# A change to a kernel

A Trainium2 kernel in Tile. Each change is traced through the code before it is run; then its result is given, and at the end why.

## The inputs

From the reference program:

~~~python
D_MODEL = 1024
BATCH = 1
SEQ = 512
DEPTH = 1
DEC_BATCH = 8
DEC_SEQ = 8
PAST_LEN = 4096
PAGE_SIZE = 128
P_DIM = 256
H_A = 4
DH_A = 64
E_A = 2 * DH_A
H_R = 4
K_R = 128
V_R = 128
HGRN_CHUNK = 32
Q_BLOCK = 128
N_GROUPS = 4
EXPERTS_PER_GROUP = 4
N_EXPERTS = N_GROUPS * EXPERTS_PER_GROUP
TOP_K = 2
D_EXPERT = 256
ROPE_THETA = 10000.0
EPS = 1e-6
NEG_INF = -1e30
ATT_WIDTH = H_A * E_A
REC_WIDTH = H_R * V_R
IN_WIDTHS = (2 * H_A * DH_A, 2 * H_A * DH_A, H_A * E_A, H_R * K_R, H_R * K_R, H_R * V_R, H_R * V_R, D_MODEL, D_MODEL)
D_IN = sum(IN_WIDTHS)
kernel_name = 'diffattn_hgrn2_hmoe_hybrid_step'
~~~

The reference program's inputs, by name, type and shape:

~~~text
x_prompt: float32 [1, 512, 1024]
x_sample: float32 [8, 8, 1024]
p_prompt: float32 [1, 1, 512, 256]
p_sample: float32 [1, 8, 8, 256]
cache_k: float32 [1, 320, 128, 4, 2, 64]
cache_v: float32 [1, 320, 128, 4, 128]
state_hgrn: float32 [1, 8, 4, 128, 128]
page_table: int32 [8, 32]
g_mix: float32 [1, 1024]
w_in: float32 [1, 1024, 5632]
lam: float32 [1, 4, 64]
g_subln: float32 [1, 128]
lb_param: float32 [2, 512]
g_rec: float32 [1, 128]
w_branch_a: float32 [1, 512, 1024]
w_branch_r: float32 [1, 512, 1024]
w_out: float32 [1, 1024, 1024]
g_ffn: float32 [1, 1024]
w_route_group: float32 [1, 1024, 4]
b_route_group: float32 [1, 4]
w_route_expert: float32 [1, 1024, 16]
b_route_expert: float32 [1, 16]
w_exp_gate: float32 [1, 16, 1024, 256]
w_exp_up: float32 [1, 16, 1024, 256]
w_exp_down: float32 [1, 16, 256, 1024]
g_ple: float32 [1, 1024]
w_ple_gate: float32 [1, 1024, 1024]
w_ple: float32 [1, 256, 1024]
g_final: float32 [1024]
~~~

## The kernel

This version passes the check below. Parts that the changes do not touch are left out, as marked.

~~~python
from collections import defaultdict
from contextlib import ExitStack
import numpy as np
import concourse.bass as bass
import concourse.tile as tile
from concourse import mybir
F32 = mybir.dt.float32
F32R = mybir.dt.float32r
BF = mybir.dt.bfloat16
I32 = mybir.dt.int32
AF = mybir.ActivationFunctionType
ALU = mybir.AluOpType
AX = mybir.AxisListType
PSUM = bass.MemoryType.PSUM
D = 1024
SEQ = 512
NB = 8
T = 8
NT = SEQ + NB * T
HALF = NT // 2
# ... lines 21 to 23 left out
H = 4
# ... lines 25 to 29 left out
NE = 16
DE = 256
MAXOV = 8
# ... lines 33 to 85 left out
CAPS = {"F": 21, "G": 2}
NMR = 12
# ... lines 88 to 113 left out
    for tl in range(NE):
        r += [wkey(tl) + (0,), wkey(tl) + (1,)] + ([wkey(tl - 1) + (2,)] if tl else [])
    return r + [wkey(NE - 1) + (2,)] + [wkey(NE) + (c,) for c in range(3)] + [("pg", c) for c in range(4)]
MORDER = _morder()
class Event:
    def __init__(self):
        self.t = None
class Lane:
    def __init__(self, gen, prio, t=0.0):
        self.gen, self.prio, self.t, self.wait, self.done, self.eng = gen, prio, t, None, Event(), None
# ... lines 124 to 162 left out
class Kern:
    def __init__(self, tc, a, o):
# ... lines 165 to 168 left out
        nc.raw = r
        self.dma = Engine(self, None, None)
        nc.tensor = self.pe = Engine(self, r.tensor, _cost_pe)
        nc.vector = Engine(self, r.vector, _cost_dve)
        nc.scalar = Engine(self, r.scalar, _cost_act)
# ... lines 174 to 180 stand in the diff
        self.lanes.append(l)
        return l.done
    def run_lanes(self, until=None):
        while self.lanes if until is None else any(e.t is None for e in until):
            ok = [l for l in self.lanes if self.can(l)]
            if not ok:
                raise RuntimeError(f"lanes stuck: {[(l.gen.__name__, l.wait) for l in self.lanes]} {self.used}")
            now = [l for l in ok if l.t <= self.pe.clk]
            if now:
                l = min(now, key=lambda x: x.prio)
            else:
                l = min(ok, key=lambda x: x.t)
                self.pe.clk = l.t
            self.lane = l
            try:
                w = next(l.gen)
                l.wait = w
            except StopIteration:
                l.done.t = l.t
                self.lanes.remove(l)
            self.lane = None
    def can(self, l):
        w = l.wait
        if w is None:
            return True
        if isinstance(w, Event):
            if w.t is None:
                return False
# ... lines 209 to 215 stand in the diff
        self.used[tag] -= n
        assert self.used[tag] >= 0
    def take(self, tag):
        self.used[tag] += 1
        assert self.used[tag] <= self.cap[tag], tag
# ... lines 221 to 232 stand in the diff
        self.n += 1
        return pool.tile(list(shape), dt, name=f"{tag}_{self.n}", tag=tag)
    def small(self, shape, dt=F32, tag="sm"):
        self.n += 1
        w = int(np.prod(shape[1:]))
        return self.pS.tile(list(shape), dt, name=f"{tag}_{self.n}", tag=f"{tag}{w}", bufs=8 if tag == "sm" and w <= 16 else 4 if tag == "oh" else 1 if tag in ("al", "w", "wx", "d") else 2)
# ... lines 239 to 241 left out
    def aside(self, f):
        t, eng = self.lane.t, self.lane.eng
        f()
        e, self.lane.t, self.lane.eng = self.lane.t + 0.2, t, eng
        return e
    def split(self, hi, lo, src):
        self.nc.scalar.copy(hi, src)
        self.nc.vector.tensor_tensor(lo, src, hi.bitcast(F32), op=ALU.subtract)
    def rstd(self, ss, n, shape):
        nc = self.nc
        self.n += 1
        w = int(np.prod(shape[1:]))
        x, ti, y, tm = (self.pS.tile(list(shape), d, name=f"{t}_{self.n}", tag=f"{t}{w}", bufs=4)
# ... lines 255 to 260 left out
        for _ in range(3):
# ... lines 262 to 291 left out
    def setup_rest(self):
# ... lines 293 to 306 left out
        one = self.small([128, 1])
# ... lines 308 to 414 left out
    def issue_w(self, j):
        i, c = j // 2, slice(j % 2 * 512, j % 2 * 512 + 512)
        raw = self.tl("raw", [128, 512])
# ... lines 418 to 431 left out
    def lane_wsplit(self):
        for i in range(60):
            yield self.wrev[2 * i]
            kind, j = CHUNKS[i]
            if kind != "out" or j not in (4, 5):
                yield ("hi", 1)
                yield ("lo", 1)
                hi, lo = self.tl("hi", [128, 1024], F32R), self.tl("lo", [128, 1024], F32R)
            else:
                yield self.midev
                yield ("Hy", 2)
                hi, lo = self.tl("Hy", [128, 1024], F32R), self.tl("Hy", [128, 1024], F32R)
            self.wsp.append((hi, lo))
            for c in range(2):
                yield self.wrev[2 * i + c]
                sl = slice(c * 512, c * 512 + 512)
# ... lines 448 to 450 left out
    def in_proj(self, i):
        nc = self.nc
        sl = [slice(0, HALF), slice(HALF, NT)]
        c = CH_AT["in", i]
        yield self.wev[2 * c]
        hi, lo = (x.rearrange("p (k c) -> p k c", k=8) for x in self.wsp[c])
# ... lines 457 to 503 left out
    def lane_main(self):
        for i in range(44):
            yield from self.in_proj(i)
        self.free("H", 8)
        self.set(self.inev)
        yield from self.branches()
        yield from self.out_second()
    def lane_gates(self):
        yield self.gatego
        for b in (1, 0):
            for m in range(8):
                yield ("F", 4 if self.midev.t is None else 1 + 2 * (1 - b))
                g = self.f()
                i = IN_AT["gg" if b else "ga", m]
                yield self.gsev[i]
                self.gev[b, m].t = self.aside(lambda: self.nc.gpsimd.dma_start(g, self.g_d[i]))
                self.gt[b, m] = g
# ... lines 521 to 542 left out
    def lane_qkv(self):
# ... lines 544 to 549 left out
        rp = self.t(self.pR, [128, 256], F32, "pgt")
# ... lines 551 to 588 left out
    def lane_attn(self):
# ... lines 590 to 596 left out
        for h in range(4):
            yield self.hev[h]
            for qb in range(4):
# ... lines 600 to 609 left out
                for c in range(2):
# ... lines 611 to 613 left out
                    nc.vector.reduce_max(mx, s[:, :n], axis=AX.X)
# ... lines 615 to 623 left out
                self.pc.append(pc[0])
                self.set(self.pev[4 * h + qb])
    def lane_mid(self, waits, st):
# ... lines 627 to 641 stand in the diff
        qz = [self.tl("raw2", [128, 2, NB, 32]) for _ in range(2)]
        for x in qz:
# ... lines 644 to 660 left out
        st = self.stn = self.t(self.pR, [128, 2 * NB], F32, "pnst")
        nc.vector.reduce_max(st[:, :NB], sv, axis=AX.X)
        nc.vector.tensor_tensor(sv, sv, st[:, :NB, None].to_broadcast([128, NB, T]), op=ALU.subtract)
# ... lines 664 to 686 left out
    def lane_scores(self):
        nc = self.nc
        self.sm = [self.t(self.pR, [128, 5], F32, f"stm{i}") for i in range(2)]
        self.sl = [self.t(self.pR, [128, 5], F32, f"stl{i}") for i in range(2)]
# ... lines 691 to 697 left out
        for u in range(4 * NB):
# ... lines 699 to 705 left out
            sc = self.tl("sc", [128, 4, 128])
# ... lines 707 to 760 left out
    def lane_batches(self):
        yield self.newev
        yield self.setev
        for b in range(NB):
            yield self.accev[b]
            yield from self.finish_batch(b)
            self.set(self.finev[b])
    def finish_batch(self, b):
        nc = self.nc
        ob = self.ob[b]
        on = self.small([128, 128])
        bm = self.small([64, 128])
        sm, sl = self.sm[b % 2], self.sl[b % 2]
        xm, xt = self.xm, self.small([128, 32])
# ... lines 775 to 796 left out
        nc.vector.scalar_tensor_tensor(w, al, 1.0, sl, op0=ALU.mult, op1=ALU.mult, accum_out=dr)
# ... lines 798 to 835 left out
        self.at = [self.t(self.pR, [128, 128], F32, f"at{i}") for i in range(2)]
# ... lines 837 to 841 left out
    def split_y(self, b, h):
        yield ("H", 1)
        hl = self.tl("H", [128, 2, NT], F32R)
        y = self.y[b, h]
        if b:
            self.split(hl[:, 0], hl[:, 1], y)
        else:
            self.split(hl[:, 0, :SEQ], hl[:, 1, :SEQ], y[:, :SEQ])
            self.split(hl[:, 0, SEQ:], hl[:, 1, SEQ:], self.yas[:, h])
        self.free("F")
        self.ysp[b, h] = hl
        self.set(self.yev[b, h])
    def branches(self):
        nc = self.nc
        sl = [slice(0, HALF), slice(HALF, NT)]
        self.mg = []
        bank = 0
        for b in (1, 0):
            for m in range(8):
                i = CH_AT["br", (1 - b) * 4 + m // 2]
                yield self.wev[2 * i + 1]
                hi, lo = (x.rearrange("p (m k c) -> p m k c", m=2, k=4)[:, m % 2] for x in self.wsp[i])
# ... lines 864 to 870 stand in the diff
                    for k in range(4):
                        yield self.yev[b, k]
                        yh, yl = self.ysp[b, k][:, 0], self.ysp[b, k][:, 1]
                        nc.tensor.matmul(ps[:, :HALF], hi[:, k], yh[:, sl[n]], start=k == 0, stop=False)
                        nc.tensor.matmul(ps[:, :HALF], hi[:, k], yl[:, sl[n]], start=False, stop=False)
                        nc.tensor.matmul(ps[:, :HALF], lo[:, k], yh[:, sl[n]], start=False, stop=k == 3)
                    self.aside(lambda: nc.vector.scalar_tensor_tensor(g[:, sl[n]], g[:, sl[n]], 1.0, ps[:, :HALF], op0=ALU.add, op1=ALU.mult))
                    self.free(tag)
                if m % 2:
                    self.free("hi")
                    self.free("lo")
                if b == 0:
                    yield ("F", 2)
                    h, l = self.f(F32R), self.f(F32R)
                    def merge():
                        nc.gpsimd.tensor_tensor(g, g, gr, op=ALU.add)
                        nc.scalar.activation(h, g, AF.Copy, scale=0.5)
                        nc.vector.scalar_tensor_tensor(l, g, 0.5, h.bitcast(F32), op0=ALU.mult, op1=ALU.subtract)
                    e = self.aside(merge)
                    self.free("F", 2)
                    self.mg.append((h, l))
                    self.mgev[m].t = e
                self.set(self.brev[8 * (1 - b) + m])
            self.free("H", 4)
    def rows_setup(self):
        nc, a = self.nc, self.a
        W = self.tt
# ... lines 898 to 912 left out
        nc.vector.tensor_scalar(self.thr, self.cb("iota16")[:, 1:5], 128.0, None, op0=ALU.mult)
        self.tidx = W("tidx", 2, 5)
# ... lines 915 to 921 stand in the diff
        return e
    def lane_route(self, i):
        nc = self.nc
        t0, n = TOK[i]
        for j in range(2):
            yield self.xev1[2 * i + j]
            lg = self.lg[:n, i]
            yield ("F", 1)
            x1 = self.x1[i]
            xs = x1[:n, j * 512:j * 512 + 512]
            hT = self.f(w=512)
            self.aside(lambda: nc.scalar.activation(hT[:n], xs, AF.Square, accum_out=self.ssq[:n, i, j:j + 1]))
            yield ("aux", 1)
            p = self.tl("aux", (128, 4, 128))
            for k in range(4):
                nc.tensor.transpose(p[:, k, :n], xs[:, k * 128:k * 128 + 128], self.cb("ident")[:n, :n])
            nc.scalar.copy(hT.rearrange("p (k t) -> p k t", k=4)[:, :, :n], p[:, :, :n])
            self.free("aux")
            if j:
                def rstd():
                    ss = self.ssq[:n, i, 0:1]
                    nc.vector.tensor_tensor(ss, ss, self.ssq[:n, i, 1:2], op=ALU.add)
                    self.rr[i] = yield from self.rstd(ss, D, [n, 1])
                er = self.spawn(rstd(), self.lane.prio)
# ... lines 946 to 954 left out
            self.free("F")
        yield er
# ... lines 957 to 975 stand in the diff
                yield from self.mload(key, a["w_gu"][e, c] if c < 2 else a["w_dn"][e])
            elif key[2] == 0:
                yield self.ovev
                yield from self.lane_further(0)
        for c in range(4):
# ... lines 981 to 1011 stand in the diff
            self.set(self.xgev[tl])
            self.lane.t -= 1.5
    def lane_mt(self, tiles):
        nc = self.nc
        for tl in tiles:
            yield self.xgev[tl]
            yield ("xs", 1)
            x = self.xg[tl]
            xs = self.tl("xs", [128, 2, 8, 128], F32R)
            for g in range(2):
                yield ("tp", 1)
                p = self.tl("tp", (128, 4, 128))
                for k in range(4):
                    c0 = (4 * g + k) * 128
# ... lines 1026 to 1032 stand in the diff
        nc = self.nc
        for tl in tiles:
            w = wkey(tl)
            yield self.xsev[tl]
            yield ("gu", 1)
            xs = self.xs[tl]
            ps = self.tl("gu", [128, 512])
            for k in range(8):
                if k % 4 == 0:
                    yield self.mwev[w + (k // 4,)]
                elif k % 2 == 0:
                    yield
                wh, wl = (x[:, (k % 4) * 512:(k % 4) * 512 + 512] for x in self.mw[w + (k // 4,)])
                nc.tensor.matmul(ps, xs[:, 0, k], wh, start=k == 0, stop=False)
# ... lines 1047 to 1053 stand in the diff
            def act():
                nc.scalar.activation(hid[:, 0], ps[:, :DE], AF.Tanh, scale=0.5)
                nc.vector.scalar_tensor_tensor(hid[:, 0], hid[:, 0], 1.0, ps[:, :DE], op0=ALU.add, op1=ALU.mult)
                nc.vector.scalar_tensor_tensor(hid[:, 1], hid[:, 0], 0.5, ps[:, DE:], op0=ALU.mult, op1=ALU.mult)
            t = self.aside(act)
            self.free("gu")
            self.hid[tl] = hid
            self.hidev[tl].t = t
    def lane_dn(self, tiles):
        nc = self.nc
        for tl in tiles:
            w = wkey(tl) + (2,)
            yield self.hidev[tl]
            yield ("tp", 1)
            hid = self.hid[tl][:, 1]
            p = self.tl("tp", (128, 2, 128))
            for k in range(2):
                nc.tensor.transpose(p[:, k], hid[:, k * 128:k * 128 + 128], self.cb("ident"))
            yield ("hs", 1)
            hs = self.tl("hs", [128, 2, 2, 128], F32R)
            self.split(hs[:, 0], hs[:, 1], p)
            self.free("tp")
            self.free("hd")
            yield self.mwev[w]
            yield ("Yo", 1)
            y = self.tl("Yo", [128, D])
            for c in range(2):
                yield ("dn", 1)
                ps = self.tl("dn", [128, 512])
                for k in range(2):
                    wh, wl = (x[:, k * 1024 + c * 512:k * 1024 + c * 512 + 512] for x in self.mw[w])
                    nc.tensor.matmul(ps, hs[:, 0, k], wh, start=k == 0, stop=False)
                    nc.tensor.matmul(ps, hs[:, 0, k], wl, start=False, stop=False)
# ... lines 1087 to 1093 stand in the diff
            self.lane.t = t0
            self.free("Yo")
        self.lane.t = t
    def moe_lanes(self, tiles, x=True):
        if x:
            self.spawn(self.lane_mx(tiles), 1)
        self.spawn(self.lane_mt(tiles), 2)
        self.spawn(self.lane_gu(tiles), 4)
        return self.spawn(self.lane_dn(tiles), 3)
    def lane_further(self, j):
        a = self.a
        e = self.nc.raw.values_load(self.ovx[0:1, j:j + 1], engines=[mybir.EngineType.SP], min_val=0, max_val=NE - 1)
        for c in range(3):
            src = a["w_gu"][bass.ds(e, 1), c] if c < 2 else a["w_dn"][bass.ds(e, 1)]
            yield from self.mload(("f", j, c), src.rearrange("o p n -> (o p) n"))
    def run(self):
        tc, nc = self.tc, self.nc
        EV = lambda n: [Event() for _ in range(n)]
        self.pools = {}
# ... lines 1113 to 1121 stand in the diff
        self.gsev, self.gev, self.gt = EV(44), {(b, m): Event() for b in range(2) for m in range(8)}, {}
        self.yev, self.ysp = {(b, h): Event() for b in range(2) for h in range(4)}, {}
        self.grow, self.x1, self.routed, self.rr = {}, [], 0, {}
# ... lines 1125 to 1130 stand in the diff
            one = lambda st, name, **k: st.enter_context(tc.tile_pool(name=name, bufs=1, **k))
            self.pK, self.pS = one(ctx, "pK"), one(ctx, "pS")
            dram = one(ctx, "dr", space=bass.MemoryType.DRAM)
            self.hf_d = dram.tile([NT, D], F32, name="hf_d")
            self.g_d = dram.tile([44, 128, NT], F32, name="g_d")
            self.y_d = dram.tile([NTL * 128, D], F32, name="y_d")
            self.pool(ctx, "pH", {"H": 8}, side="right")
# ... lines 1138 to 1178 stand in the diff
        nc = self.nc
        for h in range(4):
            ss = self.small([128, 4], F32, "pss")
            for qb in range(4):
# ... lines 1183 to 1194 left out
                self.used["p0"] -= 1
                nc.scalar.copy(pts[:, :n], pt[:, :qb + 1].rearrange("p k t -> p (k t)"))
                self.free("aux")
                yield ("aux", 1)
                po = self.tl("aux", (128, 128))
# ... lines 1200 to 1202 left out
                def end():
# ... lines 1204 to 1276 left out
    def lane_hblocks(self):
        nc = self.nc
        for h in range(4):
# ... lines 1280 to 1288 left out
            for blk in range(4):
# ... lines 1290 to 1300 left out
                st = []
# ... lines 1302 to 1312 left out
                po = self.tl("aux", [128, 128])
# ... lines 1314 to 1369 left out
            r = yield from self.rstd(ss, E, [128, 5])
# ... lines 1371 to 1377 left out
                nc.tensor.transpose(p1[:, i * 128:i * 128 + 128], y[:, i * 128:i * 128 + 128], self.cb("ident"))
            nc.tensor.transpose(p2, ys[:64], self.cb("ident")[:64, :64])
# ... lines 1380 to 1387 stand in the diff
            if self.held == 0 and h < 3:
                self.sure["hgrn"] = 3
    def tt(self, tag, *shape, dt=F32):
        return self.t(self.pT, [128, *shape], dt, tag)
    def lane_dispatch(self):
        nc, W = self.nc, self.tt
        V = nc.vector
        for e in self.lgev:
# ... lines 1396 to 1399 left out
        def argmax(v, oh, tag):
            m, eq, ix = W(tag, 5), W("eq", 5, 4), W("ix", 5)
            V.reduce_max(m, v, axis=AX.X)
            V.tensor_tensor(eq, v, bc(m[:, :, None], 5, 4), op=ALU.is_ge)
            V.scalar_tensor_tensor(eq, eq, -64.0, bc(self.io64[:, None, :], 5, 4), op0=ALU.mult, op1=ALU.add)
            V.tensor_reduce(ix, eq, axis=AX.X, op=ALU.min)
# ... lines 1406 to 1448 left out
        self.slots = self.t(self.pK, [128, NTL], I32, "slots")
        lo = W("lo", 16)
# ... lines 1451 to 1458 left out
        cnt, nov, inc, ovb, z16 = (W(t, 16) for t in ("cnt", "nov", "inc", "ovb", "z16"))
# ... lines 1460 to 1462 left out
        V.tensor_scalar(nov, cnt, 129.0, None, op0=ALU.is_ge)
        for k in range(2, 5):
            V.scalar_tensor_tensor(nov, cnt, 128.0 * k + 1, nov, op0=ALU.is_ge, op1=ALU.add)
        V.tensor_tensor_scan(inc, z16, nov, 0.0, op0=ALU.mult, op1=ALU.add)
        V.tensor_tensor(ovb, inc, nov, op=ALU.subtract)
# ... lines 1468 to 1475 left out
        self.ovx = self.t(self.pK, [128, MAXOV + 1], I32, "ovx")
# ... lines 1477 to 1489 left out
        po = self.tl("aux", (128, 2 * MAXOV))
# ... lines 1491 to 1494 left out
        V.scalar_tensor_tensor(self.slots[:, 16:], po[:, MAXOV:], 128.0, lo2, op0=ALU.mult, op1=ALU.add)
        self.free("aux")
        self.set(self.slev2)
        yield
        V.tensor_tensor(R.rearrange("p c i e -> p (c i) e"), ohf, bc(io16[:, None, :], 10, 16), op=ALU.mult)
        V.reduce_sum(ex, R.rearrange("p c i e -> p (c i) e"), axis=AX.X)
        V.scalar_tensor_tensor(x, ex, 16.0, o, op0=ALU.subtract, op1=ALU.subtract)
# ... lines 1502 to 1507 left out
        V.tensor_tensor(eg, lg[:, :, 0:4], bc(gm[:, :, None], 5, 4), op=ALU.subtract)
        V.tensor_tensor(d, v2, v1, op=ALU.subtract)
# ... lines 1510 to 1512 left out
        V.reduce_sum(se, eg, axis=AX.X)
        V.scalar_tensor_tensor(se, d, 1.0, se, op0=ALU.add, op1=ALU.mult)
        V.reciprocal(wt[:, :, 0], se)
        V.tensor_tensor(wt[:, :, 1], wt[:, :, 0], d, op=ALU.mult)
# ... lines 1517 to 1536 stand in the diff
            for c in range(2):
                nc.gpsimd.indirect_dma_start(out=y[c][:n], out_offset=None, in_=self.y_d,
# ... lines 1539 to 1545 stand in the diff
            for c in range(2):
                nc.vector.scalar_tensor_tensor(x[:n, s], ys[i][c][:n, s], self.wt[:n, i, c:c + 1], x[:n, s], op0=ALU.mult, op1=ALU.add)
            nc.scalar.activation(ys[i][1][:n, s], x[:n, s], AF.Square, accum_out=ss[i][:, h:h + 1])
        def turn(i, h):
            n = TOK[i][1]
            if h == 0:
                xs[i] = self.tl("xs", [128, 2, 8, 128], F32R)
            p = self.tl("tp", (128, 4, 128))
# ... lines 1554 to 1556 left out
            nc.scalar.copy(xs[i][:, 0, 4 * h:4 * h + 4, :n], p[:, :, :n])
            return p
        def low(i, h, p):
            n, g = TOK[i][1], slice(4 * h, 4 * h + 4)
            nc.vector.tensor_tensor(xs[i][:, 1, g, :n], p[:, :, :n], xs[i][:, 0, g, :n].bitcast(F32), op=ALU.subtract)
            self.free("tp")
        def mul(i, j, k0, k1):
            n = TOK[i][1]
            if k0 == 0:
                ps[i, j] = self.tl("gu", [128, 512])
# ... lines 1567 to 1638 left out
        ple(4, 1)
        mixed([last(4)], [])
# ... lines 1641 to 1659 stand in the diff
            self.nc.vector.tensor_tensor(
                q[:, :, a].rearrange("p x (t c) -> p x t c", c=2),
                self.qrep.rearrange("p h d n -> p (h d) n")[:, :, b * T:b * T + T, None].to_broadcast([128, 8, T, 2]),
# ... lines 1663 to 1669 stand in the diff
        for j in range(1, MAXOV):
            r0 = (NE + j) * 128
            nc.gpsimd.dma_start(self.y_d[r0:r0 + 128, :].rearrange("p (a n) -> p a n", a=2), z[:, None, :].to_broadcast([128, 2, 512]))
        self.free("F")
    def lane_x1(self):
        nc = self.nc
        yield self.yev[0, 3]
        for i, (t0, n) in enumerate(TOK):
            yield ("H", 1)
# ... lines 1679 to 1686 stand in the diff
        self.xev1[2 * i + j].t = self.aside(lambda: self.nc.vector.tensor_tensor(xs, xs, ps[:n], op=ALU.add))
    def out_mul(self, i, j, k, ps):
# ... lines 1689 to 1691 left out
        for m, w, st, sp in ((mh, wh, k == 0, False), (mh, wl, False, False), (ml, wh, False, k == 7)):
            self.nc.tensor.matmul(ps[:n], m[:, t0:t0 + n], w, start=st, stop=sp)
    def lane_out(self):
        yield self.midev
        tags = ("acc", "sc", "aux", "aux", "aux")
        ps = []
        for t in tags:
            yield (t, 1)
            ps.append(self.tl(t, [128, 512]))
        for c in range(4):
            yield self.wev[2 * CH_AT["out", c] + 1]
            for k in (2 * c, 2 * c + 1):
                yield self.mgev[k]
            for i in range(5):
                for k in (2 * c, 2 * c + 1):
                    self.out_mul(i, 0, k, ps[i])
                if c == 3:
                    yield self.x1ev[i]
                    self.out_add(i, 0, ps[i])
                    self.free(tags[i])
                yield
            self.free("hi")
            self.free("lo")
        self.set(self.outev)
    def out_second(self):
        yield self.outev
        for i in range(5):
            yield ("in", 1)
            ps = self.tl("in", [128, 512])
            for k in range(8):
                if i == 0:
                    yield self.wev[2 * CH_AT["out", 4 + k // 2] + 1]
                elif k % 2 == 0:
# ... lines 1725 to 1728 left out
        self.free("Hy", 4)
        self.free("hi", 2)
        self.free("lo", 2)
# ... lines 1732 to 1746 stand in the diff
            for s in (slice(0, 512), slice(512, D)):
# ... lines 1748 to 1764 stand in the diff
                for k in range(2):
                    nc.tensor.matmul(p[:n], ps[:, 0, k, :n], hi[k][:, sl], start=k == 0, stop=False)
                    nc.tensor.matmul(p[:n], ps[:, 0, k, :n], lo[k][:, sl], start=False, stop=False)
                    nc.tensor.matmul(p[:n], ps[:, 1, k, :n], hi[k][:, sl], start=False, stop=k == 1)
                self.aside(lambda: nc.scalar.copy(o[:n, sl], p[:n]))
                self.free("in")
            self.free("F")
# ... lines 1772 to 1777 stand in the diff
    part = lambda w: f(w.reshape(-1, 128, w.shape[-1]).transpose(1, 0, 2))
    r = {}
    xt = np.concatenate([x["x_prompt"].reshape(SEQ, D), x["x_sample"].reshape(NB * T, D)], 0)
    r["xtok"] = f(xt)
    r["xT"] = part(xt.T)
    p = np.concatenate([x["p_prompt"].reshape(SEQ, -1), x["p_sample"].reshape(NB * T, -1)], 0)
    r["pT"] = part(p.T)
    w = x["w_in"][0].reshape(8, 128, -1)
    r["w_in"] = f(np.stack([w[:, :, c:c + 128].transpose(1, 0, 2).reshape(128, 1024) for c in IN_COLS]))
    kc = x["cache_k"][0].reshape(-1, 32, 4, H, 2, 2, 32)
# ... lines 1788 to 1796 left out
    wr = np.concatenate([x["w_route_group"][0], x["w_route_expert"][0], np.zeros((D, 12), np.float32)], 1)
# ... lines 1798 to 1802 left out
    gu = np.concatenate([x["w_exp_gate"][0], x["w_exp_up"][0]], -1)
# ... lines 1804 to 1831 left out
~~~

## The check

Each version is built for the chip and then run in the instruction-level simulator with its race detector on. The run must end, and the outputs must be finite and agree with the reference within bounds. A version can fail by a data race, a semaphore race, a deadlock, NaN or inf, wrong values, a read of memory that it has not written, or a refusal by the build. The simulator fills memory that was never written with NaN and refuses most reads of bytes that still belong to an earlier tile. Tile gives a tile its slot at its first write; tiles of one tag take their slots in the order in which the code first writes them, while other ready work may be reordered; a deadlock over slots is found when the kernel is built. The race detector takes semaphore waits and drains, with what follows from them, as order. Queue order serves between TensorE's matmuls and transposes, except in the row-tile case below; on another engine it does not order a compute instruction's write after an earlier compute instruction's read, whatever the distance. It also counts as data races, when nothing orders them, two engines on one PSUM bank and 32-partition quadrant, reads included; two matmuls from different row tiles of one tiling mode into one bank and quadrant; and two Pool instructions in which different Q7 cores both read or both write the same 16 partitions, the cores being counted from each operand's start partition. A wait on an engine's compute instruction covers its earlier compute instructions. Most reads of SBUF or PSUM bytes last written under another tensor's name are refused, padding included.

## Change 1, to the kernel above

~~~diff
--- before.py
+++ after.py
@@ -174,7 +174,7 @@
         nc.gpsimd = Engine(self, r.gpsimd, lambda *x: 1.0)
         nc.sync = Engine(self, r.sync, lambda *x: 0.1)
         self.lanes, self.lane = [], None
-        self.cap, self.used = {}, {}
+        self.cap, self.used, self.bufs = {}, {}, {}
         self.sure, self.held = {"qkv": 2, "attn": 5, "hgrn": 3}, 0
     def spawn(self, gen, prio):
         l = Lane(gen, prio, self.lane.t if self.lane else 0.0)
@@ -209,7 +209,17 @@
             l.t = max(l.t, w.t)
             l.wait = None
             return True
+        if callable(w):
+            return w() is not None
         return self.used[w[0]] + (w[1]() if callable(w[1]) else w[1]) <= self.cap[w[0]]
+    def pick(self, tag, n=1, keep=lambda: 0):
+        def f():
+            for t in (tag, tag + "o"):
+                if (t == tag + "o" if self.inner else t == tag or self.fev.t is not None):
+                    if self.used[t] + n + (keep() if t == tag else 0) <= self.cap[t]:
+                        return t
+            return None
+        return f
     def set(self, ev):
         ev.t = self.lane.t
     def free(self, tag, n=1):
@@ -221,12 +231,12 @@
     def pool(self, st, name, tags, **kw):
         p = st.enter_context(self.tc.tile_pool(name=name, bufs=1, **kw))
         for k, v in tags.items():
-            self.cap[k], self.used[k] = v, 0
+            self.cap[k], self.used[k], self.bufs[k] = v, 0, v
             self.pools[k] = p
     def tl(self, tag, shape, dt=F32):
         self.n += 1
         self.take(tag)
-        return self.pools[tag].tile(list(shape), dt, name=f"{tag}_{self.n}", tag=tag, bufs=self.cap[tag])
+        return self.pools[tag].tile(list(shape), dt, name=f"{tag}_{self.n}", tag=tag, bufs=self.bufs[tag])
     def f(self, dt=F32, w=NT):
         return self.tl("F", [128, w], dt)
     def t(self, pool, shape, dt=F32, tag=None):
@@ -627,15 +637,14 @@
         for w in waits:
             yield w
         st.close()
-        self.pool(self.c1, "pB", {"Hy": 4})
-        self.pT = self.c1.enter_context(self.tc.tile_pool(name="pT", bufs=1))
+        self.pool(self.ca, "pB", {"Hy": 4})
         self.pool(self.ctx, "pP", {"po": 2}, side="right")
-        self.pool(self.ctx, "pX", {"mr": NMR}, side="right")
+        self.pool(self.ctx, "pX", {"mr": NMR - 2, "mro": 2}, side="right")
+        self.pT = self.c1.enter_context(self.tc.tile_pool(name="pT", bufs=1, side="right"))
         self.set(self.midev)
+        for h in range(4):
+            yield from self.split_y(0, h)
         self.rows_setup()
-        for b in (1, 0):
-            for h in range(4):
-                yield from self.split_y(b, h)
     def new_tokens(self):
         nc = self.nc
         yield ("raw2", 2)
@@ -864,7 +873,7 @@
                 yield self.gev[b, m]
                 g, gr = self.gt[b, m], self.gt[1, m]
                 for n in range(2):
-                    tag = ("in", "in", "sc")[bank % 3]
+                    tag = "in" if self.midev.t is None else ("in", "in", "sc")[bank % 3]
                     bank += 1
                     yield (tag, 1)
                     ps = self.tl(tag, [128, 512])
@@ -915,7 +924,7 @@
         nc.vector.tensor_copy(self.tidx, self.cb("iota16")[:, None, :5].to_broadcast([128, 2, 5]))
         self.lg, self.ssq = W("lg", 5, 32), W("ssq", 5, 2)
         nc.vector.memset(self.lg[64:, 4], 0.0)
-    def grow_load(self, i, tag="H"):
+    def grow_load(self, i, tag="mr"):
         g = self.tl(tag, [128, D])
         e = self.aside(lambda: self.nc.sync.dma_start(g, self.a["grows"][i:i + 1, :].to_broadcast([128, D])))
         self.grow[i] = g
@@ -957,19 +966,21 @@
         r = self.rr[i]
         nc.vector.scalar_tensor_tensor(lg, lg, r, self.brow[:n], op0=ALU.mult, op1=ALU.add)
         self.set(self.lgev[i])
-        yield ("H", 1)
-        hf = self.tl("H", [128, D])
+        yield ("mr", 1)
+        hf = self.tl("mr", [128, D])
         def end():
             nc.vector.scalar_tensor_tensor(hf[:n], x1[:n], r, self.grow[0][:n], op0=ALU.mult, op1=ALU.mult)
             nc.sync.dma_start(self.hf_d[t0:t0 + n, :], hf[:n])
         self.aside(end)
-        self.free("H")
+        self.free("mr")
         self.routed += 1
         if self.routed == 5:
-            self.free("H")
+            self.free("mr")
+            self.mres = 0
     def lane_mdma(self):
         a = self.a
         yield self.plev
+        yield self.brev[3]
         for key in MORDER[:-4]:
             if key[0] == "e":
                 _, e, c = key
@@ -981,31 +992,40 @@
             yield from self.mload(("pg", c), a["w_pg"][c])
     def lane_msplit(self, keys):
         nc = self.nc
+        yield self.gapev
         for key in keys:
             yield self.mrev[key + (0,)]
-            yield ("mw", 2)
-            hi, lo = self.tl("mw", [128, 2048], F32R), self.tl("mw", [128, 2048], F32R)
+            w = self.pick("mw", 2)
+            yield w
+            tag = self.mwt[key] = w()
+            hi, lo = self.tl(tag, [128, 2048], F32R), self.tl(tag, [128, 2048], F32R)
             for c in range(2):
                 yield self.mrev[key + (c,)]
                 sl = slice(c * 1024, c * 1024 + 1024)
-                raw = self.mraw[key + (c,)]
+                raw, tag = self.mraw[key + (c,)]
                 if key[0] == "pg":
                     g = self.smalls[:, SM["g_ple"][0] + 2 * key[1] + c:][:, 0:1]
                     nc.scalar.activation(hi[:, sl], raw, AF.Copy, scale=g)
                     nc.vector.scalar_tensor_tensor(lo[:, sl], raw, g, hi[:, sl].bitcast(F32), op0=ALU.mult, op1=ALU.subtract)
+                elif self.slev.t is None:
+                    nc.scalar.copy(hi[:, sl], raw)
+                    nc.gpsimd.tensor_tensor(lo[:, sl], raw, hi[:, sl].bitcast(F32), op=ALU.subtract)
                 else:
                     self.split(hi[:, sl], lo[:, sl], raw)
-                self.free("mr")
+                self.free(tag)
             self.mw[key] = (hi, lo)
             self.set(self.mwev[key])
     def lane_mx(self, tiles):
         nc = self.nc
+        yield self.gapev
         yield self.slev
         for tl in tiles:
             if tl == NE:
                 yield self.slev2
-            yield ("X", 1)
-            x = self.tl("X", [128, D])
+            w = self.pick("X")
+            yield w
+            tag = self.xt[tl] = w()
+            x = self.tl(tag, [128, D])
             nc.gpsimd.indirect_dma_start(out=x, out_offset=None, in_=self.hf_d,
                                          in_offset=bass.IndirectOffsetOnAxis(ap=self.slots[:, tl:tl + 1], axis=0))
             self.xg[tl] = x
@@ -1026,7 +1046,7 @@
                     nc.tensor.transpose(p[:, k], x[:, c0:c0 + 128], self.cb("ident"))
                 self.split(xs[:, 0, 4 * g:4 * g + 4], xs[:, 1, 4 * g:4 * g + 4], p)
                 self.free("tp")
-            self.free("X")
+            self.free(self.xt[tl])
             self.xs[tl] = xs
             self.set(self.xsev[tl])
     def lane_gu(self, tiles):
@@ -1047,7 +1067,7 @@
                 nc.tensor.matmul(ps, xs[:, 0, k], wl, start=False, stop=False)
                 nc.tensor.matmul(ps, xs[:, 1, k], wh, start=False, stop=k == 7)
                 if k % 4 == 3:
-                    self.free("mw", 2)
+                    self.free(self.mwt[w + (k // 4,)], 2)
             self.free("xs")
             yield ("hd", 1)
             hid = self.tl("hd", [128, 2, DE])
@@ -1087,7 +1107,7 @@
                     nc.tensor.matmul(ps, hs[:, 1, k], wh, start=False, stop=k == 1)
                 t = self.aside(lambda: (nc.scalar.copy if c else nc.vector.tensor_copy)(y[:, c * 512:c * 512 + 512], ps))
                 self.free("dn")
-            self.free("mw", 2)
+            self.free(self.mwt[w], 2)
             self.free("hs")
             t0, self.lane.t = self.lane.t, t
             t = self.aside(lambda: nc.gpsimd.dma_start(self.y_d[tl * 128:tl * 128 + 128, :], y))
@@ -1113,9 +1133,9 @@
         self.go, self.kvgo, self.rbev, self.qev, self.newev, self.slev, self.slev2, self.ovev, self.kvend = EV(9)
         self.xev, self.wrev, self.wev, self.zev, self.kev, self.vev = EV(8), EV(120), EV(120), EV(44), EV(128), EV(64)
         self.xev1, self.hev, self.accev, self.finev, self.ptev = EV(10), EV(4), EV(NB), EV(NB), EV(4 * NB)
-        self.cbev, self.midev, self.setev, self.inev, self.gatego, self.outev, self.plev = EV(7)
-        self.mgev, self.brev, self.x1ev, self.mn = EV(8), EV(16), EV(5), 0
-        self.lgev = EV(5)
+        self.cbev, self.midev, self.setev, self.inev, self.gatego, self.outev, self.plev, self.gapev = EV(8)
+        self.mgev, self.brev, self.x1ev, self.yrev, self.mres = EV(8), EV(16), EV(5), EV(4), 3
+        self.lgev, self.fev, self.inner, self.mwt, self.xt = EV(5), Event(), False, {}, {}
         self.qbd = {}
         self.pev, self.pc, self.hpev, self.hp, self.y = EV(16), [], EV(4), {}, {}
         self.wraw, self.wsp, self.z, self.ks, self.vs_ = [], [], {}, [], []
@@ -1125,6 +1145,7 @@
         self.mrev, self.mwev = defaultdict(Event), defaultdict(Event)
         self.mraw, self.mw, self.xg, self.xs, self.hid, self.pw = {}, {}, {}, {}, {}, []
         self.xgev, self.xsev, self.hidev = EV(NTL), EV(NTL), EV(NTL)
+        tiles = list(range(NE + 1))
         with ExitStack() as ctx:
             self.ctx = ctx
             ctx.enter_context(tc.manual_schedule())
@@ -1138,41 +1159,38 @@
             with ExitStack() as c1:
                 self.c1 = c1
                 self.pool(c1, "psA", {"in": 2, "sc": 2, "acc": 1, "aux": 3}, space=PSUM)
-                self.pJ = one(c1, "pJ")
-                self.pool(c1, "pA", {**CAPS, "raw": 3, "hi": 2, "lo": 2})
-                ck = ExitStack()
+                self.ca, ck = ExitStack(), ExitStack()
+                self.pJ = one(self.ca, "pJ")
+                self.pool(self.ca, "pA", {**CAPS, "raw": 3, "hi": 2, "lo": 2})
                 self.pR, self.pQ = one(ck, "pR"), one(ck, "pQ")
                 self.pool(ck, "pKV", {"K": 5, "V": 3, "P": 1, "pt": 2, "ob": 2, "raw2": 3, "S": 5})
-                ends, alls = [], []
+                mid, gap, alls = [self.inev], [], []
                 lanes = [(self.lane_start(), 0), (self.lane_wdma(), 0), (self.lane_kv(), 0), (self.lane_setup(), 0),
                          (self.lane_wsplit(), 0), (self.lane_scores(), 1), (self.lane_values(), 1),
-                         (self.lane_batches(), 1), (self.lane_dispatch(), 0), *((self.lane_route(i), 0) for i in range(5)),
+                         (self.lane_batches(), 1), (self.lane_dispatch(), 0), *((self.lane_route(i), 2) for i in range(5)),
                          (self.lane_qkv(), 1), (self.lane_attn(), 1), (self.lane_pv(), 1), (self.lane_hprep(), 1),
-                         (self.lane_hblocks(), 1), (self.lane_gates(), 0), (self.lane_x1(), 0), (self.lane_main(), 0),
-                         (self.lane_out(), 0), (self.lane_zero(), 0), (self.lane_ple(), 0)]
+                         (self.lane_hblocks(), 1), (self.lane_yr(), 0), (self.lane_gates(), 0), (self.lane_x1(), 0),
+                         (self.lane_main(), 2), (self.lane_out(), 0), (self.lane_zero(), 2), (self.lane_ple(), 2)]
                 for k, (g, w) in enumerate(lanes):
                     e = self.spawn(g, k)
                     alls.append(e)
                     if w:
-                        ends.append(e)
-                alls.append(self.spawn(self.lane_mid(ends + [self.inev], ck), 8))
+                        (None, mid, gap)[w].append(e)
+                alls.append(self.spawn(self.lane_mid(mid, ck), 8))
+                alls.append(self.spawn(self.lane_gap(gap), 8))
                 self.spawn(self.lane_mdma(), 0)
+                self.spawn(self.lane_msplit(MORDER), 50)
+                self.spawn(self.lane_mx(tiles), 1)
                 self.run_lanes(alls)
-            with ExitStack() as c2:
-                self.c2 = c2
-                self.pool(c2, "psB", {"tp": 2, "gu": 2, "dn": 4}, space=PSUM)
-                self.pool(c2, "pXg", {"X": 2})
-                tiles = list(range(NE + 1))
-                self.spawn(self.lane_mx(tiles), 1)
-                self.run_lanes(self.xgev[:2])
-                self.further()
-                self.pool(c2, "pM", {"mw": 8, "xs": 2})
-                c3 = ExitStack()
-                self.pool(c3, "pN", {"hd": 2, "hs": 2, "Yo": 2})
-                self.spawn(self.lane_msplit(MORDER), 0)
-                moe = self.moe_lanes(tiles, False)
-                self.spawn(self.lane_tail(moe, c3), 0)
-                self.run_lanes()
+            self.pool(ctx, "psB", {"tp": 2, "gu": 2, "dn": 4}, space=PSUM)
+            self.pool(ctx, "pN", {"hd": 2, "hs": 2, "Yo": 2})
+            self.run_lanes(self.xgev[:1])
+            self.further()
+            for l in self.lanes:
+                l.prio = min(l.prio, 1)
+            moe = self.moe_lanes(tiles, False)
+            self.spawn(self.lane_tail(moe), 0)
+            self.run_lanes()
     def more(self, n, who=None):
         return ("F", lambda: n + sum(v for k, v in self.sure.items() if k != who))
     def lane_pv(self):
@@ -1380,8 +1398,8 @@
             def end():
                 nc.vector.scalar_tensor_tensor(z[:, :SEQ], p1, self.hgrec, z[:, :SEQ], op0=ALU.mult, op1=ALU.mult)
                 nc.vector.scalar_tensor_tensor(z[:, SEQ:], p2, self.hgrec, z[:, SEQ:], op0=ALU.mult, op1=ALU.mult)
-            self.aside(end)
             self.y[1, h] = z
+            self.yrev[h].t = self.aside(end)
             self.free("aux", 2)
             self.free("F", 6)
             self.held -= 1
@@ -1517,20 +1535,19 @@
         self.wt = wt
     def mload(self, key, src):
         for c in range(2):
-            if self.mn < 12:
-                yield self.brev[self.mn + 2]
-            self.mn += 1
-            yield ("mr", 1)
-            raw = self.tl("mr", [128, 1024])
+            w = self.pick("mr", 1, lambda: self.mres)
+            yield w
+            tag = w()
+            raw = self.tl(tag, [128, 1024])
             t = self.aside(lambda: self.nc.sync.dma_start(raw, src[:, c * 1024:c * 1024 + 1024]))
-            self.mraw[key + (c,)] = raw
+            self.mraw[key + (c,)] = raw, tag
             self.mrev[key + (c,)].t = t
-    def lane_tail(self, moe, st):
+    def lane_tail(self, moe):
         nc = self.nc
         yield moe
         yield self.mwev["pg", 3]
-        st.close()
-        yield ("mr", 11)
+        yield ("mr", 10)
+        yield ("mro", 1)
         ys, ss, xs, ps, r2 = [], [], {}, {}, {}
         for i, (t0, n) in enumerate(TOK):
             y = [self.tl("mr", [128, D]) for _ in range(2)]
@@ -1539,7 +1556,7 @@
                                              in_offset=bass.IndirectOffsetOnAxis(ap=self.rows[:n, c * 5 + i:c * 5 + i + 1], axis=0))
             ys.append(y)
             ss.append(self.small([128, 4], F32, f"s4{i}_")[:n])
-        self.grow_load(1, "mr")
+        self.grow_load(1, "mro")
         half = lambda h: slice(h * 512, h * 512 + 512)
         def add(i, h):
             n, x, s = TOK[i][1], self.x1[i], half(h)
@@ -1641,19 +1658,18 @@
         store(4)
     def further(self):
         nc, tc = self.nc, self.tc
-        keep = self.lanes, dict(self.cap), dict(self.used), dict(self.pools)
-        self.lanes = []
-        with ExitStack() as st:
-            self.pool(st, "pO", {"mr": 6, "mw": 6, "X": 1, "xs": 1, "hd": 1, "hs": 1, "Yo": 1})
-            nov = nc.raw.values_load(self.ovx[0:1, MAXOV:MAXOV + 1], min_val=0, max_val=MAXOV)
-            with ExitStack() as si:
-                for j in range(1, MAXOV):
-                    si.enter_context(tc.If(nov > j))
-                    self.spawn(self.lane_further(j), 0)
-                    self.spawn(self.lane_msplit([("f", j, c) for c in range(3)]), 0)
-                    self.moe_lanes([NE + j])
-                    self.run_lanes()
-        self.lanes, self.cap, self.used, self.pools = keep
+        keep = self.lanes, dict(self.used)
+        self.lanes, self.inner = [], True
+        nov = nc.raw.values_load(self.ovx[0:1, MAXOV:MAXOV + 1], min_val=0, max_val=MAXOV)
+        with ExitStack() as si:
+            for j in range(1, MAXOV):
+                si.enter_context(tc.If(nov > j))
+                self.spawn(self.lane_further(j), 0)
+                self.spawn(self.lane_msplit([("f", j, c) for c in range(3)]), 0)
+                self.moe_lanes([NE + j])
+                self.run_lanes()
+        assert self.used == keep[1]
+        self.lanes, self.inner, self.fev.t = keep[0], False, 0.0
     def query(self, b):
         q = self.qbd[b] = self.t(self.pQ, [128, 8, 2, 16], F32, f"qbd{b % 2}")
         for a in range(2):
@@ -1663,7 +1679,7 @@
                 self.cb("camask")[:, None, None, 2 * a:2 * a + 2].to_broadcast([128, 8, T, 2]), op=ALU.mult)
     def lane_zero(self):
         nc = self.nc
-        yield self.brev[12]
+        yield self.outev
         yield ("F", 1)
         z = self.f(w=512)
         nc.gpsimd.memset(z, 0.0)
@@ -1679,8 +1695,9 @@
             x1 = self.tl("H", [128, D])
             self.x1ev[i].t = self.aside(lambda: nc.sync.dma_start(x1[:n], self.a["xtok"][t0:t0 + n, :]))
             self.x1.append(x1)
-        yield ("H", 1)
+        yield ("mr", 1)
         self.grow_load(0)
+        self.mres -= 1
     def out_add(self, i, j, ps):
         n = TOK[i][1]
         xs = self.x1[i][:n, j * 512:j * 512 + 512]
@@ -1732,15 +1749,14 @@
         self.free("F", 16)
     def lane_ple(self):
         nc, a = self.nc, self.a
-        yield self.brev[1]
-        yield ("mr", 6)
+        yield self.midev
         raw, hi, lo = ([self.tl("mr", [128, D], d) for _ in range(2)] for d in (F32, F32R, F32R))
         self.set(self.plev)
-        e = [self.aside(lambda: nc.gpsimd.dma_start(raw[k], a["w_pl"][:, k])) for k in range(2)]
         yield ("G", 2)
         rp = [self.tl("G", [128, NT]) for _ in range(2)]
-        for k in range(2):
-            nc.gpsimd.dma_start(rp[k], a["pT"][:, k])
+        e = [self.aside(lambda: nc.sync.dma_start(raw[k], a["w_pl"][:, k])) for k in range(2)]
+        e += [self.aside(lambda: nc.sync.dma_start(rp[k], a["pT"][:, k])) for k in range(2)]
+        yield self.yev[0, 3]
         for k in range(2):
             self.lane.t = max(self.lane.t, e[k])
             yield
@@ -1748,17 +1764,17 @@
                 self.split(hi[k][:, s], lo[k][:, s], raw[k][:, s])
                 yield
             self.free("mr")
-        yield self.outev
         for i, (t0, n) in enumerate(TOK):
-            yield ("F", 1)
+            if i > 1:
+                yield self.x1ev[4]
+            tag = "po" if i < 2 else "H"
+            yield (tag, 1)
+            o = self.tl(tag, [128, D])
+            yield ("F", 3)
             ps = self.tl("F", [128, 2, 2, 128], F32R)
             for k in range(2):
                 self.split(ps[:, 0, k, :n], ps[:, 1, k, :n], rp[k][:, t0:t0 + n])
-            tag = "po" if i < 2 else "H"
-            yield (tag, 1)
-            o = self.tl(tag, [128, D])
             for j in range(2):
-                yield self.brev[15]
                 yield ("in", 1)
                 p = self.tl("in", [128, 512])
                 sl = slice(j * 512, j * 512 + 512)
@@ -1772,6 +1788,18 @@
             self.pw.append(o)
         self.free("G", 2)
         self.free("mr", 4)
+    def lane_yr(self):
+        yield self.inev
+        for h in range(4):
+            yield self.yrev[h]
+            yield from self.split_y(1, h)
+    def lane_gap(self, waits):
+        for w in waits:
+            yield w
+        self.ca.close()
+        self.pool(self.ctx, "pXg", {"X": 1, "Xo": 1})
+        self.pool(self.ctx, "pM", {"mw": 6, "mwo": 2, "xs": 2})
+        self.set(self.gapev)
 def host(inputs):
     x = {k: np.asarray(v) for k, v in inputs.items()}
     f = lambda v: np.ascontiguousarray(v)
~~~

### Trace

1. The diff, in order.
 - `Kern.__init__`, `pool`, `tl`: a new dict `bufs`, which now gives the slot count.
 - `can`, `pick`: a callable may be a wait; `pick` chooses `tag` or `tag+"o"`.
 - `lane_mid`: `pB` goes to `ca`, `mr` splits into 10 + `mro` 2, `pT` moves to the right side after them, `split_y(0,h)` now precedes `rows_setup`.
 - `branches`: only PSUM tag `in` until `midev`.
 - `grow_load`, `lane_route`: `H` becomes `mr`; `mres` is a reserve.
 - `lane_mdma`, `lane_msplit`, `lane_mx`, `lane_mt`, `lane_gu`, `lane_dn`: gates `brev[3]` and `gapev`, tags recorded in `mwt`, `xt`; one Pool subtract.
 - `run`: `ca`, `mid`/`gap` lists, early `msplit`/`mx`, later `psB`, `pN`; `further` without pool `pO`.
 - `lane_hblocks`, `lane_yr`: `yrev`, split of y[1,h] outside `lane_mid`.
 - `mload`, `lane_tail`, `lane_zero`, `lane_x1`, `lane_ple`, `lane_gap`: tags and waits.

2. `pick`: can a chosen slot be gone when `tag = w()` runs? `run_lanes` rebuilds `ok`, selects one lane and calls `next(l.gen)` in the same pass. Nothing runs between `can` and `w()`, and the following `tl` calls have no yield before them. `Event` objects and tuples are tested properly: an Event goes out by `isinstance`, and a tuple is not callable. With `inner` false and `fev.t` None only the plain tag qualifies; with `inner` true only the "o" tag does.

3. Pool stacking. The right side holds `pH`, then `pP`, `pX`, then `pT`; `c1` ends first and removes `pT`, the top. On the left, `pJ`, `pA` are in `ca`, then `ck`; `lane_mid` closes `ck` and puts `pB` on `ca`; `lane_gap` closes `ca` and puts `pXg`, `pM` on `ctx`. Each side is closed from the top.

4. Space at the gap. New left pools: X 2×4 KiB, mw 8×8 KiB, xs 2×8 KiB = 88 KiB. What leaves: F 21×2304 B, G 2×2304, raw 3×2048, hi and lo 4×4096, Hy 4×4096 = 91,904 B, plus `pJ`. So 90,112 B replace at least 91,904 B. `pN` (16 KiB) arrives only after `pT` is gone, as part of a set that stood with `mr` before. No growth that matters. PSUM: `psA` has 8 banks, `psB` has 8, and `psB` opens after `c1` has ended.

5. Does any lane use `pA` or `pB` after `ca.close()`? The gap list holds the routes, main, zero and ple. Main ends with `out_second`, which frees Hy, hi, lo and F 16; zero and ple free their F; ple frees G. `lane_gates` has had all its gates consumed by `branches`, and `lane_out` precedes `outev`. `lane_dispatch` may still run; its printed tiles come from `pT`, `pK`, `aux`. What its left-out lines take, and what lives in `pJ`, is not printed; no verdict rests there.

6. `rows_setup` now follows four `split_y(0,h)`. Could `lane_route` or `lane_x1` see `self.lg` or `pT` unset? `lane_x1` waits for `yev[0,3]`, set in the last line of the fourth split. No yield stands between that line and `self.rows_setup()`, so the setup runs in the same `next`. Closed.

7. H, cap 8. `self.free("H", 8)` comes before `self.set(self.inev)`; `lane_yr` waits for `inev` and takes 4, `lane_mid` takes 4: 8 in use. After branch b=1, 4 are freed and x1[0..3] take them; after b=0, 4 more are freed and x1[4] takes one. `lane_ple` waits for `x1ev[4]` when i > 1 and takes 3: 5 + 3 = 8. Could ple rob x1? The `x1ev[4]` wait forbids it.

8. Can branch b=1 starve before `midev`? It needs y[1,h], whose split needs only H and F's release; `yrev[h].t` is assigned after `self.y[1, h] = z`. It uses tag `in`, freed by `in_proj`. `lane_mid` needs `inev` and the w=1 lanes, none of which waits for a branch. For F, gates before `midev` still demand 4 free, so they stop at 18 used as earlier; y[1] freeing early adds room. After `midev` gates leave 2 free, ple's `("F", 3)` leaves 2 after its one tile, and merge takes 2 then frees 2. mg ends at 16, plus zero, ple or route: within 21. No cycle.

9. mr, cap 10. ple takes 6 at `midev` without a tuple wait: `lane_x1` may have at most 1 and `mload` waits for `plev`, so `take` holds. `mload` needs used + 1 + mres ≤ 10. With ple 6 and mres 3, one slot serves weights; `lane_x1` takes grow 0 and lowers mres to 2; routes keep 2 for `hf`. Later, used may reach 8 by weights and grow while `hf` still has a place. On the fifth route grow is freed and mres becomes 0. The suspicion that weights fill the pool and block `hf`, hence `gapev`, hence the split that would free them, closes on `keep()`.

10. The sync queue: could a weight load stand before an `hf` store and wait on a slot that the store gates? `mload` gets a slot only after the code has emitted the split that frees it, and those follow `gapev`, after all routes. Issue order agrees with dependence.

11. The Pool line `nc.gpsimd.tensor_tensor(lo[:, sl], raw, hi[:, sl].bitcast(F32), ...)`: three SBUF operands, all from partition 0, 1024 columns. The Trainium skill bars GpSimd from PSUM. `hi` is written by ScalarE under its own name and Tile supplies the cross-engine wait; lo goes to TensorE likewise. Each Q7 core keeps its own partitions in successive halves.

12. `further`. For j=1: six `mro` loads of cap 2, each freed by msplit; two `mwo` per key, freed by `lane_gu` after k=3 and k=7, then by `lane_dn`; `Xo` 1, xs, hd, hs, Yo from empty shared pools, since outer gu/mt/dn are not yet spawned. All tags return, so `assert self.used == keep[1]` holds. Outer lanes meanwhile hold at most mw 6, mr 10, X 1, on tags the inner code never draws. For j=7 the tile is NE+7=23, the same arithmetic. `xgev[:1]` suits X cap 1: a second would need `lane_mt`.

13. After `fev.t = 0.0` the outer lanes draw on both tags; frees use the recorded `mwt`, `xt` and raw tag. The four pg keys need 8 tiles: 6 mw + 2 mwo, available once moe has ended. The tail waits for `mr` 10 and `mro` 1, takes 5×2 = 10 mr and one mro. Exact.

14. ple data: `rp` and `raw` are DMA-written before `yield self.yev[0, 3]`, and each split reads under the same names. `po` exists because `midev` follows its pool. PSUM `in` is freed each half, with no bank held across a wait. `lane_zero` writes y_d before the If writes, through one tracked DRAM tile.

15. Weighing: no fault follows from a printed line. The riskiest new access is msplit's writing of `pM` over former `pA` bytes while dispatch still runs; `yield self.gapev`, after the lanes printed as users of `pA`, closes it. What remains is the unseen use of `pJ` or F by dispatch. The forecast is that the version passes.

Verdict before the run: it passes the check (chance of passing: 72 in 100).

### Result

The version passed the check.

## Why change 1 passed

A near version deadlocked:

~~~text
DeadlockException: Deadlock detected!
Tile mr_1472_10006 (needed by I-9995, BassTileConditionalBlock from kernel.py::1650) is waiting for a slot of tag 'mr' of pool 'pX' (bufs=12); only 10 of that tag's slots are held (by mr_1247_8641, mr_1309_9059, mr_1385_9636, mr_1415_9754, mr_1416_9756, mr_1417_9758, mr_1467_9952, mr_1468_9954, mr_1469_9956, mr_1470_9958), but this control-flow block can't start until as many are free as its body uses.
If the tiles on a line above must be live at the same time, raise bufs= for their tag or give some of them another tag.
  line 1844, in kernel: with tile.TileContext(nc) as tc:
~~~

From that version to this one (the hunks that bear on the fault; 10 others are left out):

~~~diff
--- before.py
+++ after.py
@@ -210,5 +210,15 @@
             l.wait = None
             return True
+        if callable(w):
+            return w() is not None
         return self.used[w[0]] + (w[1]() if callable(w[1]) else w[1]) <= self.cap[w[0]]
+    def pick(self, tag, n=1, keep=lambda: 0):
+        def f():
+            for t in (tag, tag + "o"):
+                if (t == tag + "o" if self.inner else t == tag or self.fev.t is not None):
+                    if self.used[t] + n + (keep() if t == tag else 0) <= self.cap[t]:
+                        return t
+            return None
+        return f
     def set(self, ev):
         ev.t = self.lane.t
@@ -630,6 +640,5 @@
         self.pool(self.ca, "pB", {"Hy": 4})
         self.pool(self.ctx, "pP", {"po": 2}, side="right")
-        self.pool(self.ctx, "pX", {"mr": NMR}, side="right")
-        self.cap["mr"] -= 2
+        self.pool(self.ctx, "pX", {"mr": NMR - 2, "mro": 2}, side="right")
         self.pT = self.c1.enter_context(self.tc.tile_pool(name="pT", bufs=1, side="right"))
         self.set(self.midev)
@@ -1123,5 +1136,5 @@
         self.cbev, self.midev, self.setev, self.inev, self.gatego, self.outev, self.plev, self.gapev = EV(8)
         self.mgev, self.brev, self.x1ev, self.yrev, self.mres = EV(8), EV(16), EV(5), EV(4), 3
-        self.lgev = EV(5)
+        self.lgev, self.fev, self.inner, self.mwt, self.xt = EV(5), Event(), False, {}, {}
         self.qbd = {}
         self.pev, self.pc, self.hpev, self.hp, self.y = EV(16), [], EV(4), {}, {}
@@ -1173,6 +1186,4 @@
             self.pool(ctx, "pN", {"hd": 2, "hs": 2, "Yo": 2})
             self.run_lanes(self.xgev[:1])
-            for k, n in (("mr", 2), ("mw", 2), ("X", 1)):
-                self.cap[k] += n
             self.further()
             for l in self.lanes:
@@ -1525,8 +1536,10 @@
     def mload(self, key, src):
         for c in range(2):
-            yield ("mr", lambda: 1 + self.mres)
-            raw = self.tl("mr", [128, 1024])
+            w = self.pick("mr", 1, lambda: self.mres)
+            yield w
+            tag = w()
+            raw = self.tl(tag, [128, 1024])
             t = self.aside(lambda: self.nc.sync.dma_start(raw, src[:, c * 1024:c * 1024 + 1024]))
-            self.mraw[key + (c,)] = raw
+            self.mraw[key + (c,)] = raw, tag
             self.mrev[key + (c,)].t = t
     def lane_tail(self, moe):
@@ -1646,5 +1660,5 @@
         nc, tc = self.nc, self.tc
         keep = self.lanes, dict(self.used)
-        self.lanes = []
+        self.lanes, self.inner = [], True
         nov = nc.raw.values_load(self.ovx[0:1, MAXOV:MAXOV + 1], min_val=0, max_val=MAXOV)
         with ExitStack() as si:
@@ -1656,5 +1670,5 @@
                 self.run_lanes()
         assert self.used == keep[1]
-        self.lanes = keep[0]
+        self.lanes, self.inner, self.fev.t = keep[0], False, 0.0
     def query(self, b):
         q = self.qbd[b] = self.t(self.pQ, [128, 8, 2, 16], F32, f"qbd{b % 2}")
~~~

The easiest place to break was `further`, whose If body takes raw weight tiles while the outer lanes still hold theirs. The rule comes from the message: a control-flow block "can't start until as many are free as its body uses". It names tag 'mr', `bufs=12`, 10 held, needed by a `BassTileConditionalBlock`. Two slots were free, so the body's demand exceeded two.

In the near version both sides drew on one tag. `self.cap["mr"] -= 2` limited the outer lanes to 10, and the loop just before `further` raised the cap again by 2. `mload` then let the body take whatever `used` left below 12. Likely the ten held tiles could not be released before the block; the message does not say what held them.

This version declares `{"mr": NMR - 2, "mro": 2}`. In `pick`, `t == tag + "o" if self.inner` sends the body to `mro` alone, and `self.fev.t is not None` keeps the outer lanes off it until `further` has ended. So both `mro` slots, all that the tag has, are free when the block starts, however many `mr` tiles are held.

On a chip. No chip run of this version is shown, and a pass in the simulator leaves that open.

The trace in hindsight. Step 12 decided it: the outer tiles sit "on tags the inner code never draws", which is what the near version lacked. It did not state that here the block needs both `mro` slots free at the start. Step 15 instead named `pM` over `pA` bytes as riskiest.

Step 8 is false in "After `midev` gates leave 2 free": `1 + 2 * (1 - b)` is 1 for b=1, leaving 0; only b=0 asks 3 and leaves 2. Step 10 is false in "gets a slot only after the code has emitted the split that frees it": with `lane_ple` at 6 of 10, the first load takes an unused slot before `gapev`.

Steps 5 and 15 left `lane_dispatch` and `pJ` on left-out lines; the pass settles these for the simulator.

To carry over. When Tile code inside an If shares a pool tag with tiles held outside it, check that the slots the body itself takes can all be free before the block starts; a Python-side count that fits instruction by instruction does not show that.
